# A change to a kernel

A Trainium2 kernel in raw Bass. Each change is traced through the code before it is run; then its result is given, and at the end why.

## The inputs

From the reference program:

~~~python
D_MODEL = 1024
BATCH = 1
SEQ = 256
DEPTH = 2
CHUNK = 64
PLE_DIM = 256
EPS = 1e-6
N_EVEN = (DEPTH + 1) // 2
N_ODD = DEPTH // 2
MIX_WIDTH = D_MODEL
A_HEADS = 8
A_HEAD_DIM = MIX_WIDTH // 2 // A_HEADS
A_WIDTH = A_HEADS * A_HEAD_DIM
GMLP_BLOCK = 128
B_WIDTH = MIX_WIDTH - A_WIDTH
CONV_W = 3
AB_IN = 2 * A_WIDTH + 3 * B_WIDTH
C_HEAD_DIM = 128
C_HEADS = D_MODEL // C_HEAD_DIM
C_WIDTH = C_HEADS * C_HEAD_DIM
D_FF = ((8 * D_MODEL // 3 + 127) // 128) * 128
N_EXPERTS = 8
TOP_K = 2
E_FF = 7 * D_MODEL // 2
kernel_name = "hybrid_gmlp_shortconv_hgrn2_moe_trunk"
_drawn_inputs = setup_inputs
def setup_inputs(seed: int = 0) -> dict:
    key = jax.random.key(seed)
    ks = iter(jax.random.split(key, 32))
    f32 = jnp.float32
    def nrm(shape, scale):
        return jax.random.normal(next(ks), shape, f32) * scale
    return {
        "x": nrm((BATCH, SEQ, D_MODEL), 1.0),
        "p": nrm((DEPTH, BATCH, SEQ, PLE_DIM), 1.0),
        "norm_g": 1.0 + nrm((DEPTH, 4, D_MODEL), 0.1),
        "w_in_ab": nrm((N_EVEN, D_MODEL, AB_IN), D_MODEL ** -0.5),
        "a_ln_g": 1.0 + nrm((N_EVEN, A_WIDTH), 0.1),
        "a_ln_b": nrm((N_EVEN, A_WIDTH), 0.1),
        "a_ws": nrm((N_EVEN, A_HEADS, GMLP_BLOCK, GMLP_BLOCK), GMLP_BLOCK ** -0.5),
        "a_bs": 1.0 + nrm((N_EVEN, A_HEADS, GMLP_BLOCK), 0.1),
        "b_conv": nrm((N_EVEN, CONV_W, B_WIDTH), CONV_W ** -0.5),
        "w_out_ab": nrm((N_EVEN, MIX_WIDTH, D_MODEL), MIX_WIDTH ** -0.5),
        "ffn_w_gu": nrm((N_EVEN, D_MODEL, 2 * D_FF), D_MODEL ** -0.5),
        "ffn_w_down": nrm((N_EVEN, D_FF, D_MODEL), D_FF ** -0.5),
        "w_in_c": nrm((N_ODD, D_MODEL, 4 * C_WIDTH), D_MODEL ** -0.5),
        "lb_param": nrm((DEPTH, C_WIDTH), 0.5),
        "c_onorm_g": 1.0 + nrm((N_ODD, C_WIDTH), 0.1),
        "w_out_c": nrm((N_ODD, C_WIDTH, D_MODEL), C_WIDTH ** -0.5),
        "w_router": nrm((N_ODD, D_MODEL, N_EXPERTS), D_MODEL ** -0.5),
        "b_router": nrm((N_ODD, N_EXPERTS), 0.01),
        "e_w_gu": nrm((N_ODD, N_EXPERTS, D_MODEL, 2 * E_FF), D_MODEL ** -0.5),
        "e_w_down": nrm((N_ODD, N_EXPERTS, E_FF, D_MODEL), E_FF ** -0.5),
        "ple_w_proj": nrm((DEPTH, PLE_DIM, D_MODEL), PLE_DIM ** -0.5),
        "ple_w_gate": nrm((DEPTH, D_MODEL, D_MODEL), D_MODEL ** -0.5),
    }
def setup_inputs(seed=0):
    import zlib
    import numpy as np
    out = dict(_drawn_inputs(seed))
    spreads = {}
    factors = {}
    for name, (base, spread) in spreads.items():
        noise = np.random.default_rng([zlib.crc32(name.encode()), seed]).standard_normal(out[name].shape)
        drawn = base * np.exp(spread * noise) if base else spread * noise
        out[name] = __import__('jax').numpy.asarray(drawn.astype(out[name].dtype))
    for name, factor in factors.items():
        out[name] = (out[name] * factor).astype(out[name].dtype)
    return out
~~~

## The kernel

This version passes the check below. Parts that the changes do not touch are left out, as marked.

~~~python
from contextlib import ExitStack
import concourse.bass as bass
from concourse import mybir
ALU = mybir.AluOpType
ACT = mybir.ActivationFunctionType
AXX = mybir.AxisListType.X
F32 = mybir.dt.float32
F32R = mybir.dt.float32r
BF16 = mybir.dt.bfloat16
I32 = mybir.dt.int32
U8 = mybir.dt.uint8
P = 128
# ... lines 13 to 19 left out
def trunk(nc, x_d, pT_d, columns_d, norm_g, w_in_ab, a_ln_g, a_ln_b, wsT_d, w_out_ab, ffn_w_gu,
# ... lines 21 to 23 left out
    T = SEQ // P
    KT = D // P
    HK = KT // 2
    FF = ffn_w_down.shape[1]
    FB = FF // 256
    E = e_w_down.shape[1]
    EF = e_w_down.shape[2]
    EU = EF // N
    ITEM = 6 * EU
    XTRA = T * P * 2 // (P + 1)
    ITEMS = E + XTRA
# ... lines 35 to 40 left out
    G_PLE0 = G_FFN + 3 * FB
    G_INC = G_PLE0 + 5
    G_OUTC = G_INC + 16
    G_MOE = G_OUTC + 4
    assert G_MOE % RING == 0 and ITEM % RING == 0 and G_MOE % RAW == 0
    with ExitStack() as ctx:
        def sb(name, shape, dt=F32):
            return ctx.enter_context(nc.sbuf_tensor(name, shape, dt))
        def sem(name):
            return ctx.enter_context(nc.semaphore(name))
# ... lines 51 to 63 left out
        before = sb("before", [P, P])
# ... lines 65 to 80 left out
        PS = ctx.enter_context(nc.psum_tensor("PS", [P, 8, N], F32))
# ... lines 82 to 118 left out
        acc = area(0, 2).rearrange("p (t n) -> p t n", t=T)
# ... lines 120 to 129 left out
        by_rank = spare[:, 66:66 + 2 * T].rearrange("p (k t) -> p k t", k=2)
# ... lines 131 to 134 left out
        x_full = [sem(f"x_full{t}") for t in range(T)]
        raw_full = [(sem(f"raw_full{i}a"), sem(f"raw_full{i}b")) for i in range(RING)]
        hi_done, lo_done, used = sem("hi_done"), sem("lo_done"), sem("used")
        gain_full, gain_free = sem("gain_full"), sem("gain_free")
        columns_full, router_full, ws_full, ln_full, p_full = (
            sem("columns_full"), sem("router_full"), sem("ws_full"), sem("ln_full"), sem("p_full"))
        consts, seg_in = sem("consts"), sem("seg_in")
        s_wsE, s_wr = sem("wsT_ready"), sem("wr_split")
        xT_psum, xT_act, xT_ready = sem("xT_psum"), sem("xT_act"), sem("xT_ready")
        xn_ready = sem("xn_ready")
        ss_ready, rstd_ready = sem("ss_ready"), sem("rstd_ready")
        y_squared = sem("y_squared")
        x_ready, y_half = sem("x_ready"), sem("y_half")
        v_gelu, vn_ready, xb_ready, c_ready, bg_ready, u_ready = (
            sem("v_gelu"), sem("vn_ready"), sem("xb_ready"), sem("c_ready"), sem("bg_ready"), sem("u_ready"))
        cT_psum, cT_ready, bgT_psum, yb_ready, gm_done, ya_ready = (
            sem("cT_psum"), sem("cT_ready"), sem("bgT_psum"), sem("yb_ready"), sem("gm_done"), sem("ya_ready"))
        yT_psum, ybT_ready, yb_act, ya_act, yaT_ready = sem("yT_psum"), sem("ybT_ready"), sem("yb_act"), sem("ya_act"), sem("yaT_ready")
        silu_done, h_ready, cur_step = sem("silu_done"), sem("h_ready"), sem("cur_step")
        hT_psum, hT_act, hT_ready = sem("hT_psum"), sem("hT_act"), sem("hT_ready")
        pT_act, pT_ready = sem("pT_act"), sem("pT_ready")
        gate_act = sem("gate_act")
        f_evac, q_evac, i_evac, g_evac = (
            sem("f_evac"), sem("q_evac"), sem("i_evac"), sem("g_evac"))
        fT_psum, fT_act, k_ready, qT_psum, qT_act = (
            sem("fT_psum"), sem("fT_act"), sem("k_ready"), sem("qT_psum"), sem("qT_act"))
        qk_ready, at_done = sem("qk_ready"), sem("at_done")
        o_done, o_sq, o_ready = sem("o_done"), sem("o_sq"), sem("o_ready")
        exp_ask, exp_done = sem("exp_ask"), sem("exp_done")
        lg_done, lg_max, lg_exp, sel_cnt, cnt_done, table_ready = (
            sem("lg_done"), sem("lg_max"), sem("lg_exp"), sem("sel_cnt"), sem("cnt_done"), sem("table_ready"))
        sel_ready, tsel_psum, selT_ready = sem("sel_ready"), sem("tsel_psum"), sem("selT_ready")
        gat_done, xg_act, xg_ready = sem("gathered"), sem("xg_act"), sem("xg_ready")
        ye_act, ye_ready, sc_done, acc_done = sem("ye_act"), sem("ye_ready"), sem("scattered"), sem("acc_done")
        x_stored, src_psum, src_ready, x_rows = sem("x_stored"), sem("src_psum"), sem("src_ready"), sem("x_rows")
# ... lines 170 to 175 stand in the diff
        def raw_slot(g):
            return g % RAW if g < G_MOE else g % RING
        def raw_part(g, s):
            k = raw_slot(g)
            return raw[:, k, s * HW:(s + 1) * HW] if k < RAW else more_raw[k - RAW][:, s * HW:(s + 1) * HW]
        def raw_count(g, turns):
            if g < G_MOE:
                return turns * (16 * RING // RAW) + 16 * (g // RAW + 1)
            return turns * 16 + 16 * ((g - G_MOE) // RING + 1 + (G_MOE // RAW if g % RING < RAW else 0))
        def tile_bank(t, final):
            return 4 - 3 * t if final else 4 + 2 * t
        embed_banks = ((0, 1, 2, 3), (0, 3, 6, 7))
        Y_OUT, Y_FFN, Y_PLE0, Y_OUTC, Y_MOE, Y_PLE1 = 0, 2, 5, 7, 9, 10
        ROOT = D ** -0.5
        assert ROOT == 2.0 ** -5
        def level_bank(n):
            return 4 + 2 * (n % 2)
        def x_count(stage, t, c):
            return 2 * (stage * T + t) + c + 1
        def rstd(n, t):
            return ss[:, 6 + t:7 + t] if n == 0 else lbc[:, 2, 2 * (n - 1) + t:2 * (n - 1) + t + 1]
        def y_rstd(t):
            return lbc[:, 2, 6 + t:7 + t]
        block = ctx.enter_context(nc.Block())
        @block.sync
        def _(sp):
# ... lines 202 to 227 left out
            with sp.Fori(0, (FB - 1) // 2) as it:
# ... lines 229 to 231 left out
            load_down(G_PLE0 - 1, FB - 1)
            def load_proj(layer, g, turns=0):
                load(g, ple_w_proj[layer].rearrange("(p r) n -> p (r n)", p=P), turns)
            def load_gate(layer, g, turns=0):
                for j in range(4):
                    load(g + j, ple_w_gate[4 * layer + j], turns)
# ... lines 238 to 249 left out
            def unit_gu(g, e, u, turns, first=False):
                for q in range(4):
                    if first and q == RAW:
                        sp.wait_ge(o_ready, T)
                    src = e_w_gu[bass.ds(e, 1), bass.ds(u * 4 + q, 1), :, :]
                    load(g + q, src.rearrange("e g p n -> p (e g n)"), turns, first and q < RAW)
# ... lines 256 to 259 left out
            def load_item(i, e, following):
                with sp.Fori(0, EU - 1) as u:
                    unit_gu(G_MOE + 4, e, u + 1, i * EU + u)
                    unit_down(G_MOE + 8, e, u, i * EU + u)
                if following is not None:
                    unit_gu(G_MOE + ITEM - 2, following, 0, i * EU)
# ... lines 266 to 269 left out
            unit_gu(G_MOE, 0, 0, 0, True)
# ... lines 271 to 274 left out
            last_item = sp.value_load(itab[0:1, 0:1], min_val=E - 1, max_val=ITEMS - 1)
            with sp.If(last_item > E - 1):
                with sp.Fori(E - 1, last_item) as i:
# ... lines 278 to 280 left out
            e = sp.value_load(itab[0:1, bass.ds(last_item - (E - 2), 1)], min_val=0, max_val=E - 1)
            load_item(last_item, e, None)
            load_gate(1, G_MOE + 1, last_item * EU + EU)
# ... lines 284 to 290 left out
        def _(pool):
            count = [0]
            def step(ins):
                count[0] += 1
                ins.then_inc(pool_step, 1)
                pool.wait_ge(pool_step, count[0])
# ... lines 297 to 331 left out
            last_item = pool.value_load(itab[0:1, 0:1], min_val=E - 1, max_val=ITEMS - 1)
            def write_rows(i):
                pool.wait_ge(dst_ready, i + 1)
                pool.wait_ge(y_evac, i + 1)
                pool.sem_inc(y_seen, 1)
                pool.indirect_dma_start(ybuf[:, :], bass.IndirectOffsetOnAxis(ap=dst, axis=0), yo,
                                        None).then_inc(rows_written, 16)
            with pool.Fori(0, last_item) as i:
                pool.wait_ge(src_ready, i + 1)
                pool.wait_ge(gat_done, i * 2 + 2)
                pool.sem_inc(y_seen, 1)
                pool.indirect_dma_start(xg_rows, None, xbuf[:, :], bass.IndirectOffsetOnAxis(ap=origin, axis=0)).then_inc(x_rows, 16)
                write_rows(i)
            write_rows(last_item)
            pool.wait_ge(rows_written, last_item * 16 + 16)
            pool.wait_ge(gat_done, last_item * 2 + 2)
            pool.sem_inc(y_seen, 1)
            pool.dma_start(acc, ybuf[0:SEQ, :].rearrange("(t p) n -> p t n", p=P)).then_inc(y_loaded, 16)
            pool.dma_start(xn[:, :, :], ybuf[SEQ:ROWS, :].rearrange("(t p) n -> p t n", p=P)).then_inc(y_loaded, 16)
        @block.tensor
        def _(pe):
# ... lines 353 to 358 left out
            def part(g, s, t, pair, h, first, last):
                for j in (2 * s, 2 * s + 1):
                    r = slice(j * N, (j + 1) * N)
                    tok = slice(t * P, (t + 1) * P)
                    m = split_matmul(PS[:, banks_of[pair][t], :], xT_hi[:, HK * h + j, tok], xT_lo[:, HK * h + j, tok],
                                     w_hi[:, g % RING, r], w_lo[:, g % RING, r],
                                     first and j == 0, last and j == HK - 1)
                return m
            def half_granule(g, pair, h, first, last, turns=0):
                for s in range(2):
                    pe.wait_ge(lo_done, turns * 2 * RING + (2 * g + s + 1))
                    for t in range(T):
                        m = part(g, s, t, pair, h, first, last)
                    m.then_inc(used, 1)
            def seg(g, pair, h, t, first, last, ready=None, closing=False, turns=0):
                if ready is not None:
                    pe.wait_ge(xT_ready, 2 * (ready + t) + h + 1)
                for s in range(2):
                    if t == 0:
                        pe.wait_ge(lo_done, turns * 2 * RING + (2 * g + s + 1))
                    m = part(g, s, t, pair, h, first, last)
                    if t == T - 1:
                        m.then_inc(used, 1)
                if closing and t == 0:
                    m.then_inc(y_half, 1)
            def tile_by_tile(granules, ready, turn=(), closing=False, turns=0):
                for t in range(T):
                    for g, pair, h, first, last in granules:
                        if g == granules[-1][0] and t < len(turn):
                            turn[t]()
                        seg(g, pair, h, t, first, last, ready, closing and last, turns)
# ... lines 390 to 474 left out
            def ffn_down(g, n, turns=0, first=False):
                pe.wait_ge(hT_ready, n)
                for r in range(2):
# ... lines 478 to 481 left out
                    m.then_inc(used, 1)
            def ffn_last(g, n):
                pe.wait_ge(hT_ready, n)
                pe.wait_ge(lo_done, 2 * g + 2)
                for t in range(T):
                    for c in range(2):
                        for r in range(2):
                            m = down_part(g, r, c, t, False, r == 1)
                            if t == T - 1 and c == 1:
                                m.then_inc(used, 1)
                        if not (t == T - 1 and c == 1):
                            m.then_inc(y_half, 1)
            def gu_seg(k, t):
                seg(G_FFN + k, k // 2, k % 2, t, k % 2 == 0, k % 2 == 1, T)
            for k in range(3):
                gu_seg(k, 0)
            turn_x(0, 1)
            gu_seg(3, 0)
            for k in range(3):
                gu_seg(k, 1)
            ffn_turn(1, 0)
            gu_seg(3, 1)
            ffn_down(G_FFN + 4, 1, 0, True)
            ffn_turn(2, 1)
            ffn_gu(G_FFN + 5, 2)
            ffn_down(G_FFN + 7, 2)
            ffn_turn(3, 2)
            with pe.Fori(0, (FB - 3) // 2) as it:
                for j in range(2):
                    ffn_gu(G_FFN + 8 + 3 * j, 3 + j, it)
                    ffn_down(G_FFN + 10 + 3 * j, 2 * it + (j + 3), it)
                    ffn_turn(2 * it + (j + 4), 3 + j)
            ffn_last(G_PLE0 - 1, FB)
            def proj_half(layer, g, kk, turns=0):
                pe.wait_ge(lo_done, turns * 2 * RING + (2 * g + kk + 1))
                for c in range(2):
                    for t in range(T):
                        a_hi, a_lo = (v[:, kk * T + t, :] for v in pT_split[layer])
                        w = slice(kk * D + c * N, kk * D + (c + 1) * N)
                        m = split_matmul(PS[:, embed_banks[layer][2 * c + t], :], a_hi, a_lo,
                                         w_hi[:, g % RING, w], w_lo[:, g % RING, w], kk == 0, kk == 1)
                m.then_inc(used, 1)
            def ple_gate(g, stage, xt, following, final, turns=0):
                pair = OUT_FINAL if final else OUT
                tile_by_tile([(g + j, pair + j // 2, j % 2, j % 2 == 0, j % 2 == 1) for j in range(4)],
                             xt, [lambda: turn_x(stage, 1, final)] + following, True, turns)
            pe.wait_ge(pT_ready, 1)
            proj_half(0, G_PLE0, 0)
            turn_x(1, 0)
            proj_half(0, G_PLE0, 1)
            ple_gate(G_PLE0 + 1, 1, 2 * T, [lambda: turn_x(2, 0)], False)
            def proj(n, evac=None):
                c, h = n // 2, n % 2
                if evac:
                    pe.wait_ge(*evac)
                half_granule(G_INC + n, c % 2, h, h == 0, h == 1)
            def turn_heads(src, signal):
                for hd in range(HEADS):
                    for t in range(T):
                        c = (hd % 2) * SEQ + t * P
                        m = pe.transpose(PS[:, 4 + hd // 2, c:c + P], src[:, t, hd * P:(hd + 1) * P], ident[:, :])
                    if hd % 2:
                        m.then_inc(signal, 1)
            def level(n):
                pe.wait_ge(qk_ready, n + 1)
                for hd in range(HEADS):
                    for t in range(T):
                        tok = slice(t * P, (t + 1) * P)
                        if n == 0:
                            c = (hd % 2) * SEQ + t * P
                            m = pe.matmul(PS[:, 4 + hd // 2, c:c + P], kT[:, hd, tok], qT[:, hd, tok],
# ... lines 553 to 634 left out
            pe.matmul(PS[:, 1, 2 * E:3 * E], ones[:, :], chosen[:, 1, :], start=False, stop=True,
                      skip_group_check=True).then_inc(cnt_done, 1)
            def gather(half):
                for k in range(HK * half, HK * (half + 1)):
                    for t in range(T):
                        m = pe.matmul(PS[:, 6 + half, (k % 4) * P:(k % 4 + 1) * P], xn[:, t, k * P:(k + 1) * P],
                                      sel[:, t, :], start=(t == 0), stop=(t == T - 1), skip_group_check=True)
                m.then_inc(gat_done, 1)
            def turn_sel():
                for t in range(T):
                    m = pe.transpose(PS[:, 3, t * P:(t + 1) * P], sel[:, t, :], ident[:, :])
                m.then_inc(tsel_psum, 1)
            def turn_src():
                for t in range(T):
                    m = pe.matmul(PS[:, 3, 1:2], sel[:, t, :], token[:, t:t + 1], start=(t == 0), stop=(t == T - 1),
                                  skip_group_check=True)
                m.then_inc(src_psum, 1)
            def turn_xg(n):
                pe.wait_ge(x_rows, n * 16)
                for k in range(KT):
                    m = pe.transpose(PS[:, 6 + k // HK, (k % HK) * P:(k % HK + 1) * P], xg_rows[:, k * P:(k + 1) * P], ident[:, :])
                    if k % HK == HK - 1:
                        m.then_inc(gat_done, 1)
            def turn_rows():
                pe.matmul(PS[:, 3, 0:1], ident[:, :], marks[:, 3:4], start=True, stop=False, skip_group_check=True)
                for t in range(T):
# ... lines 661 to 668 stand in the diff
                        for j in range(HK):
                            if j % 2 == 0:
                                pe.wait_ge(lo_done, turns * 2 * RING + (2 * (g + 2 * side + h) + j // 2 + 1))
                            r = slice(j * N, (j + 1) * N)
                            s = (g + 2 * side + h) % RING
                            m = split_matmul(PS[:, side, :], xT_hi[:, HK * h + j, 0:P], xT_lo[:, HK * h + j, 0:P],
                                             w_hi[:, s, r], w_lo[:, s, r], h == 0 and j == 0, h == 1 and j == HK - 1)
                            if j % 2:
                                m.then_inc(used, 1)
            def unit_turn(n):
                pe.wait_ge(h_ready, n)
                hv = hh.rearrange("p (j q r) -> p j r q", j=2, r=2)
                for j in range(2):
                    for r in range(2):
                        c = (j * 2 + r) * P
                        m = pe.transpose(PS[:, 2, c:c + P], hv[:, j, r, :], ident[:, :])
                m.then_inc(hT_psum, 1)
            def unit_down(g, n, last, turns, first=False):
                pe.wait_ge(hT_ready, n)
                for j in range(2):
                    for r in range(2):
                        pe.wait_ge(lo_done, turns * 2 * RING + (2 * (g + j) + r + 1))
                        for c in range(2):
                            a = slice((j * 2 + r) * P, (j * 2 + r + 1) * P)
                            w = slice(r * D + c * N, r * D + (c + 1) * N)
                            s = (g + j) % RING
                            m = split_matmul(PS[:, 4 + c, :], hT_hi[:, a], hT_lo[:, a],
                                             w_hi[:, s, w], w_lo[:, s, w], first and j == 0 and r == 0,
                                             last and j == 1 and r == 1)
                        m.then_inc(used, 1)
            def last_down(g, n, turns):
                pe.wait_ge(hT_ready, n)
                for j, r, c in ((0, 0, 0), (0, 0, 1), (0, 1, 0), (0, 1, 1), (1, 0, 0), (1, 1, 0), (1, 0, 1), (1, 1, 1)):
                    if c == 0:
                        pe.wait_ge(lo_done, turns * 2 * RING + (2 * (g + j) + r + 1))
                    a = slice((j * 2 + r) * P, (j * 2 + r + 1) * P)
                    w = slice(r * D + c * N, r * D + (c + 1) * N)
                    s = (g + j) % RING
                    m = split_matmul(PS[:, 4 + c, :], hT_hi[:, a], hT_lo[:, a], w_hi[:, s, w], w_lo[:, s, w],
                                     False, j == 1 and r == 1)
                    if c == 1:
                        m.then_inc(used, 1)
# ... lines 711 to 723 stand in the diff
                def unit(u):
                    unit_gu(G_MOE + 4, i * EU + u)
                    unit_down(G_MOE + 8, i * EU + u + (FB + 1), False, i * EU + u)
                    unit_turn(i * EU + u + (FB + 2))
                with pe.Fori(1, EU - 2) as u:
                    unit(u)
                if not last:
# ... lines 731 to 736 stand in the diff
                    pe.wait_ge(dst_ready, i + 2)
                    turn_rows()
                    unit_gu(G_MOE + ITEM - 2, i * EU, i * 2 + 4)
                    unit_down(G_MOE + ITEM + 2, i * EU + (FB + EU), True, i * EU)
            warm(6)
            pe.wait_ge(xn_ready, T)
            pe.wait_ge(sel_ready, 1)
            gather(0)
            gather(1)
            pe.wait_ge(cur_step, 1)
            turn_rows()
            warm(5)
            unit_gu(G_MOE, 0, 2)
            pe.wait_ge(table_ready, 1)
            last_item = pe.value_load(itab[0:1, 0:1], min_val=E - 1, max_val=ITEMS - 1)
            with pe.Fori(0, last_item) as i:
                item(i, False)
            item(last_item, True)
            for t, c in ((0, 0), (0, 1), (1, 0), (1, 1)):
                if t == 0:
                    pe.wait_ge(ye_ready, c + 1)
                o, q = PS[:, (4, 1)[t] + c, :], slice(HK * c, HK * (c + 1))
# ... lines 759 to 767 stand in the diff
                    if t == 0 and j == 2:
                        turn_x(4, 1, True)
                    seg(G_MOE + 1 + j, OUT_FINAL + j // 2, j % 2, t, j % 2 == 0, j % 2 == 1, 6 * T, j % 2 == 1,
                        last_item * EU + EU)
        @block.scalar
        def _(act):
            def hi(g, turns=0):
                for s in range(2):
                    part = slice(s * HW, (s + 1) * HW)
                    if g >= RING:
                        act.wait_ge(used, turns * 2 * RING + (2 * (g - RING) + s + 1))
                    act.wait_ge(raw_full[raw_slot(g)][s], raw_count(g, turns))
                    act.activation(w_hi[:, g % RING, part], raw_part(g, s), ACT.Copy).then_inc(hi_done, 1)
            def product(g, turns=0):
                act.wait_ge(used, turns * 2 * RING + 2 * g)
            def his(a, b):
                for g in range(a, b):
                    hi(g)
            def xT_half(t, n, v, b, final=False):
                act.wait_ge(xT_psum, 2 * T * n + 2 * t + b + 1)
                for j in range(HK):
                    kt, src = HK * b + j, PS[:, tile_bank(t, final) + b, j * P:(j + 1) * P]
                    m = act.activation(xT_hi[:, kt, t * P:(t + 1) * P], src, ACT.Copy,
                                       scale=1.0 if v is None else vcol[:, v + kt:v + kt + 1])
                m.then_inc(xT_act, 1)
            def xT(t, n, v, final=False):
                for b in range(2):
                    xT_half(t, n, v, b, final)
            def square_y(t, c, src):
                act.activation(junk[:, t * D + c * N:t * D + (c + 1) * N], src, ACT.Square, scale=ROOT,
# ... lines 798 to 800 left out
            def square_x(t):
                act.activation(junk[:, t * D:(t + 1) * D], x[:, t, :], ACT.Square, scale=ROOT,
                               accum_out=ss[:, 4 + t:5 + t]).then_inc(ss_ready, 1)
            def by_tile(dst, src, func, n, signal):
                act.wait_ge(rstd_ready, T * n + T)
                for t in range(T):
                    m = act.activation(dst[:, t, :], src[:, t, :], func, scale=rstd(n, t))
# ... lines 808 to 818 left out
            act.activation(wr_hi, wr[:, :, :], ACT.Copy).then_inc(s_wr, 1)
# ... lines 820 to 822 left out
            product(G_AB + 2)
            by_tile(av, PS[:, 0:2, :], ACT.Gelu_apprx_tanh, 0, v_gelu)
            his(7, 9)
            product(G_AB + 4)
            by_tile(xb, PS[:, 2:4, :], ACT.Copy, 0, xb_ready)
            his(9, 12)
            product(G_AB + 8)
            by_tile(bg, PS[:, 6:8, :], ACT.Copy, 0, bg_ready)
            act.wait_ge(cT_psum, 1)
            act.activation(cT[:, :, 2:SEQ + 2], PS[:, 2:4, :].rearrange("p b (k s) -> p (b k) s", k=2),
                           ACT.Copy).then_inc(cT_ready, 1)
            his(12, 14)
            product(G_AB + 10)
            act.wait_ge(ybT_ready, 1)
            act.activation(xT_hi[:, HK:KT, :], ybT, ACT.Copy).then_inc(yb_act, 1)
            by_tile(uu, PS[:, 0:2, :], ACT.Gelu_apprx_tanh, 0, u_ready)
            act.wait_ge(yT_psum, 1)
            act.activation(xT_hi[:, 0:HK, :], PS[:, 0:2, :].rearrange("p b (k s) -> p (b k) s", k=2),
                           ACT.Copy).then_inc(ya_act, 1)
# ... lines 842 to 847 left out
            for c in range(2):
                product(G_OUT + 3 + c)
# ... lines 850 to 854 left out
            def silu(b):
                for t in range(T):
                    m = act.activation(sg[:, t * 256:(t + 1) * 256], PS[:, 2 * (b % 2) + t, 0:256], ACT.Silu,
                                       scale=rstd(1, t))
                m.then_inc(silu_done, 1)
            def hT(n, b):
                act.wait_ge(hT_psum, n)
                act.activation(hT_hi[:, :], PS[:, b, :], ACT.Copy).then_inc(hT_act, 1)
            product(G_FFN + 2)
# ... lines 864 to 867 left out
            product(G_FFN + 4)
# ... lines 869 to 873 left out
            product(G_FFN + 7)
# ... lines 875 to 877 left out
            with act.Fori(0, (FB - 3) // 2) as it:
                for j in range(2):
                    hi(27 + 3 * j, it)
                    hi(28 + 3 * j, it)
                    product(G_FFN + 10 + 3 * j, it)
# ... lines 883 to 885 left out
            def pT(n):
                act.wait_ge(p_full, 16 * n)
                act.activation(pT_split[n - 1][0], pT_in.rearrange("p (k c) -> p k c", c=P), ACT.Copy).then_inc(pT_act, 1)
            def gate(t, c, final=False):
                act.activation(embeds[1 if final else 0][:, t, c, :], PS[:, tile_bank(t, final) + c, :], ACT.Sigmoid).then_inc(gate_act, 1)
            product(G_PLE0 - 2)
            pT(1)
# ... lines 893 to 897 left out
            product(G_PLE0)
# ... lines 899 to 901 left out
            product(G_PLE0 + 1)
            xT(1, 2, None)
            his(52, 54)
            for t in range(T):
                if t:
                    his(54, 56)
                for c in range(2):
                    if t == 0:
                        act.wait_ge(y_half, Y_PLE0 + c + 1)
                    else:
                        product(G_PLE0 + 3 + 2 * c)
# ... lines 913 to 917 left out
            product(G_INC + 2)
            by_tile(f_nat[:, :, 0:N], PS[:, 0:2, :], ACT.Copy, 2, f_evac)
            his(59, 61)
            product(G_INC + 4)
            by_tile(f_nat[:, :, N:D], PS[:, 2:4, :], ACT.Copy, 2, f_evac)
            his(61, 62)
            product(G_INC + 6)
            by_tile(q_nat[:, :, 0:N], PS[:, 0:2, :], ACT.Copy, 2, q_evac)
# ... lines 926 to 930 left out
            product(G_INC + 8)
            by_tile(q_nat[:, :, N:D], PS[:, 2:4, :], ACT.Copy, 2, q_evac)
# ... lines 933 to 937 left out
            product(G_INC + 10)
            by_tile(iv[:, :, 0:N], PS[:, 0:2, :], ACT.Copy, 2, i_evac)
            his(66, 68)
            product(G_INC + 12)
            by_tile(iv[:, :, N:D], PS[:, 2:4, :], ACT.Copy, 2, i_evac)
            his(68, 70)
            product(G_INC + 14)
# ... lines 945 to 947 left out
            product(G_INC + 16)
# ... lines 949 to 955 left out
            def scale_x(t):
                act.wait_ge(rstd_ready, 3 * T + t + 1)
                act.activation(xn[:, t, :], x[:, t, :], ACT.Copy, scale=rstd(3, t)).then_inc(xn_ready, 1)
# ... lines 959 to 965 left out
            for c in range(2):
                product(G_OUTC + 2 + 2 * c)
# ... lines 968 to 977 left out
            def xg(n):
                for b in range(2):
                    act.wait_ge(gat_done, n * 2 + (b - 1))
                    for j in range(HK):
                        k = HK * b + j
                        m = act.activation(xT_hi[:, k, 0:P], PS[:, 6 + b, j * P:(j + 1) * P], ACT.Copy,
                                           scale=vcol[:, V_N12 + k:V_N12 + k + 1])
                    m.then_inc(xg_act, 1)
            def unit_silu():
                act.activation(sg, PS[:, 0, :], ACT.Silu).then_inc(silu_done, 1)
            act.activation(sg[:, 0:1], ones[:, 0:1], ACT.Silu)
            xg(1)
            hi(77)
            def output(g, turns):
                product(g, turns)
                act.activation(yo, PS[:, 4:6, :].rearrange("p b n -> p (b n)"), ACT.Copy).then_inc(y_evac, 1)
            def item(i, last):
                product(G_MOE + 2, i * EU)
                unit_silu()
                hi(G_MOE + 7, i * EU)
                output(G_MOE + 4, i * EU)
                hT(i * EU + (FB + 1), 2)
                hi(G_MOE + 8, i * EU)
                hi(G_MOE + 9, i * EU)
                if last:
                    act.wait_ge(tsel_psum, 1)
                    act.activation(selT[:, :, :], PS[:, 3, 0:T * P].rearrange("p (t c) -> p t c", t=T),
                                   ACT.Copy).then_inc(selT_ready, 1)
                def unit(u, end):
                    for q in (10, 11, 12):
# ... lines 1008 to 1013 stand in the diff
                    hi(G_MOE + 13, i * EU + u)
                    hi(G_MOE + 14, i * EU + u)
                    hT(i * EU + u + (FB + 2), 2)
# ... lines 1017 to 1030 stand in the diff
                item(i, False)
            item(last_item, True)
            ended = last_item * EU + EU
            for c in range(2):
                if c == 0:
                    act.wait_ge(y_half, Y_MOE + 1)
                else:
                    product(G_MOE, ended)
                act.activation(ye_hi[:, HK * c:HK * (c + 1), :],
                               PS[:, 4 + c, :].rearrange("p (k c) -> p k c", k=HK), ACT.Copy).then_inc(ye_act, 1)
            def square_acc(t):
                for c in range(2):
                    act.wait_ge(acc_done, T + 2 * t + c + 1)
                    square_y(t, c, acc[:, t, c * N:(c + 1) * N])
            square_acc(0)
            hi(G_MOE + 4, ended)
            xT_half(0, 6, None, 0, True)
            product(G_MOE + 1, ended)
            xT_half(0, 6, None, 1, True)
            square_acc(1)
            for c in range(2):
                act.wait_ge(y_half, Y_PLE1 + c + 1)
                gate(0, c, True)
                if c == 0:
                    xT(1, 6, None, True)
            for c in range(2):
                product(G_MOE + 3 + 2 * c, ended)
                gate(1, c, True)
        @block.vector
        def _(dve):
# ... lines 1061 to 1066 left out
            def step(ins):
                emit(ins)
                settle()
# ... lines 1070 to 1094 left out
            def norm_x(n, t):
# ... lines 1096 to 1098 left out
                dve.sem_inc(rstd_ready, 1)
            def weigh_y(t, c, gains, src):
# ... lines 1101 to 1103 left out
                if t == T - 1 and c == 1 and gains < 5:
                    settle()
                    dve.sem_inc(gain_free, 1)
# ... lines 1107 to 1118 left out
            def xT_half(t, n, v, b, final=False):
                dve.wait_ge(xT_act, 2 * T * n + 2 * t + b + 1)
                for j in range(HK):
                    kt, src = HK * b + j, PS[:, tile_bank(t, final) + b, j * P:(j + 1) * P]
                    dst, up = xT_lo[:, kt, t * P:(t + 1) * P], xT_hi[:, kt, t * P:(t + 1) * P].bitcast(F32)
                    if v is None:
# ... lines 1125 to 1146 left out
            dve.sem_inc(exp_ask, 1)
# ... lines 1148 to 1185 left out
            dve.wait_ge(used, 2 * (G_AB + 6))
# ... lines 1187 to 1214 left out
            dve.sem_inc(ybT_ready, 1)
# ... lines 1216 to 1238 left out
            for c in range(2):
                dve.wait_ge(used, 2 * (G_OUT + 3 + c))
# ... lines 1241 to 1247 left out
            def hidden(n, b):
                dve.wait_ge(silu_done, n)
# ... lines 1250 to 1267 left out
            with dve.Fori(0, (FB - 3) // 2) as it:
# ... lines 1269 to 1274 left out
            def pT(n):
                dve.wait_ge(pT_act, n)
                up, low = pT_split[n - 1]
                dve.tensor_tensor(low, pT_in.rearrange("p (k c) -> p k c", c=P), up.bitcast(F32),
                                  ALU.subtract).then_inc(pT_ready, 1)
# ... lines 1280 to 1287 left out
            pT(1)
# ... lines 1289 to 1295 left out
            dve.wait_ge(used, 2 * G_PLE0)
# ... lines 1297 to 1318 left out
            dve.sem_inc(qk_ready, 1)
# ... lines 1320 to 1338 left out
            dve.sem_inc(qk_ready, 1)
            lo(64)
            for lv in range(1, 8):
# ... lines 1342 to 1350 left out
                dve.sem_inc(qk_ready, 1)
# ... lines 1352 to 1358 left out
            dve.sem_inc(qk_ready, 1)
            dve.wait_ge(g_evac, 2)
            dve.wait_ge(gain_full, 48)
            for t in range(T):
                step(dve.tensor_tensor(gg[:, t, :], gg[:, t, :], gain[:, :], ALU.mult))
                if t == T - 1:
                    dve.sem_inc(gain_free, 1)
# ... lines 1366 to 1387 left out
            for c in range(2):
                dve.wait_ge(used, 2 * (G_OUTC + 2 + 2 * c))
# ... lines 1390 to 1423 left out
            dve.sem_inc(lg_max, 1)
# ... lines 1425 to 1432 left out
            dve.sem_inc(sel_cnt, 1)
# ... lines 1434 to 1480 left out
            which = rt[:, 192:192 + XTRA * E].rearrange("p (j e) -> p j e", j=XTRA)
            named = rt[:, 192 + XTRA * E:192 + 2 * XTRA * E].rearrange("p (j e) -> p j e", j=XTRA)
            moved = rt[:, 128:128 + XTRA * T * E].rearrange("p (j t e) -> p j t e", j=XTRA, t=T)
            every = [P, XTRA, T, E]
            step(dve.tensor_tensor(pair, later, by_col(over), ALU.mult))
            emit(dve.tensor_reduce(place, pair, AXX, ALU.add))
            step(dve.tensor_reduce(head[:, 0:1], over, AXX, ALU.add))
            emit(dve.tensor_scalar(head[:, 0:1], head[:, 0:1], float(E - 1), None, ALU.add))
            emit(dve.memset(head[:, 1:2], float(E - 1)))
            step(dve.tensor_tensor(which, place.unsqueeze(1).broadcast_to([P, XTRA, E]),
                                   iota_c[:, 0:XTRA].unsqueeze(2).broadcast_to([P, XTRA, E]), ALU.is_equal))
            step(dve.tensor_tensor(which, which, over.unsqueeze(1).broadcast_to([P, XTRA, E]), ALU.mult))
            emit(dve.tensor_tensor(named, which, iota_c[:, 0:E].unsqueeze(1).broadcast_to([P, XTRA, E]), ALU.mult))
            further = row[:, :, E + 1:E + 1 + XTRA]
            for v, extra in ((slot.rearrange(tE, t=T), tab[:, 0, :, E + 1:E + 1 + XTRA]),
                             (gates.rearrange(tE, t=T), tab[:, 1, :, E + 1:E + 1 + XTRA]), (rows, further)):
                step(dve.tensor_tensor(moved, v.unsqueeze(1).broadcast_to(every),
                                       which.unsqueeze(2).broadcast_to(every), ALU.mult))
                step(dve.tensor_reduce(extra.rearrange("p t j -> p j t"), moved, AXX, ALU.add))
            emit(dve.tensor_scalar(further, further, float(P), None, ALU.add))
            emit(dve.tensor_reduce(head[:, 2:2 + XTRA], named, AXX, ALU.add))
            step(dve.tensor_scalar(tab[:, 0, :, E + 1:E + 1 + XTRA], tab[:, 0, :, E + 1:E + 1 + XTRA], -float(P), None, ALU.add))
            dve.tensor_copy(itab[0:1, 0:2 + XTRA], head[0:1, :]).then_inc(table_ready, 1)
            dve.wait_ge(table_ready, 1)
            last_item = dve.value_load(itab[0:1, 0:1], min_val=E - 1, max_val=ITEMS - 1)
            lo(77)
# ... lines 1507 to 1513 stand in the diff
                step(dve.tensor_tensor(part_gate, gates, rank, ALU.mult))
# ... lines 1515 to 1523 stand in the diff
            def item(i, last):
                unit_hidden(i * EU + (FB + 1))
                lo(G_MOE + 7, i * EU)
                hT(i * EU + (FB + 1), 2)
                if not last:
                    dve.wait_ge(src_psum, i + 1)
                    dve.tensor_copy(origin, PS[:, 3, 1:2]).then_inc(src_ready, 1)
                lo(G_MOE + 8, i * EU)
                lo(G_MOE + 9, i * EU)
                def unit(u, end):
# ... lines 1534 to 1539 stand in the diff
                        dve.wait_ge(rows_written, i * 16 + 16)
                        dve.tensor_copy(dst, PS[:, 3, 0:1]).then_inc(dst_ready, 1)
                    lo(G_MOE + 13, i * EU + u)
# ... lines 1543 to 1558 stand in the diff
                dve.wait_ge(cur_step, i + 2)
                compare()
                item(i, False)
            item(last_item, True)
            for c in range(2):
                dve.wait_ge(ye_act, c + 1)
                dve.tensor_tensor(ye_lo[:, HK * c:HK * (c + 1), :], PS[:, 4 + c, :].rearrange("p (k c) -> p k c", k=HK),
                                  ye_hi[:, HK * c:HK * (c + 1), :].bitcast(F32), ALU.subtract).then_inc(ye_ready, 1)
            def add_acc(t):
                for c in range(2):
                    dve.wait_ge(sc_done, 2 * t + c + 1)
                    part = acc[:, t, c * N:(c + 1) * N]
                    dve.scalar_tensor_tensor(out=part, in0=PS[:, (4, 1)[t] + c, :], scalar=cur[:, 0, t:t + 1], in1=part,
                                             op0=ALU.mult, op1=ALU.add).then_inc(acc_done, 1)
            def weigh_acc(t):
                for c in range(2):
                    dve.wait_ge(acc_done, T + 2 * t + c + 1)
                    weigh_y(t, c, 5, acc[:, t, c * N:(c + 1) * N])
            add_acc(0)
            weigh_acc(0)
            stats_y(3, 0)
            add_y(4, 0)
            add_acc(1)
            xT(0, 6, None, True)
            weigh_acc(1)
            stats_y(3, 1)
            add_y(4, 1)
            lo(G_MOE + 4, last_item * EU + EU)
# ... lines 1587 to 1593 left out
_LAID_OUT = ["x", "pT", "columns", "norm_g", "w_in_ab", "a_ln_g", "a_ln_b", "a_wsT", "w_out_ab", "ffn_w_gu",
             "ffn_w_down", "w_in_c", "c_onorm_g", "w_out_c", "w_router", "b_router", "e_w_gu", "e_w_down",
             "ple_w_proj", "ple_w_gate"]
def granules(w, sides=1, columns=512):
    n, rows, m = w.shape
    w = w.reshape(n, 2, 4, P, sides, m // sides // columns, columns)
    w = w.transpose(0, 5, 1, 3, 2, 4, 6)
    return w.reshape(n, 2 * m // sides // columns, P, 4 * sides * columns)
# ... lines 1602 to 1606 left out
def kernel(**inputs):
# ... lines 1608 to 1619 left out
    data["pT"] = data["p"][:, 0].reshape(2, -1, P, 2).transpose(0, 2, 3, 1).reshape(2, P, -1)
# ... lines 1621 to 1631 left out
~~~

## The check

Each version is built for the chip and then run in the instruction-level simulator with its race detector on. The run must end, and the outputs must be finite and agree with the reference within bounds. A version can fail by a data race, a semaphore race, a deadlock, NaN or inf, wrong values, a read of memory that it has not written, or a refusal by the build. The simulator fills memory that was never written with NaN and refuses most reads of bytes that still belong to an earlier tile.

## Change 1, to the kernel above

~~~diff
--- before.py
+++ after.py
@@ -170,6 +170,7 @@
         rows_zero, rows_psum, dst_ready, y_evac, rows_written, y_loaded, y_seen = (
             sem("rows_zero"), sem("rows_psum"), sem("dst_ready"), sem("y_evac"), sem("rows_written"), sem("y_loaded"),
             sem("y_seen"))
+        rank_ready, acc_scaled = sem("rank_ready"), sem("acc_scaled")
         dve_step, pool_step = sem("dve_step"), sem("pool_step")
         stored = sem("stored")
         more_raw = [area(k, 2) for k in (2, 5, 7)]
@@ -661,8 +662,8 @@
                     m = pe.matmul(PS[:, 3, 0:1], sel[:, t, :], cur[:, 1, t:t + 1], start=False, stop=(t == T - 1),
                                   skip_group_check=True)
                 m.then_inc(rows_psum, 1)
-            def unit_gu(g, turns, tokens=None):
-                for side in range(2):
+            def unit_gu(g, turns, tokens=None, sides=(0, 1)):
+                for side in sides:
                     for h in range(2):
                         if tokens is not None and side == 0:
                             pe.wait_ge(xg_ready, tokens + (h - 1))
@@ -711,13 +712,15 @@
                     elif j == 1 and r == 1:
                         m.then_inc(y_half, 1)
             def item(i, last):
+                pe.wait_ge(silu_done, i * EU + (FB + 1))
+                unit_gu(G_MOE + 4, i * EU, None, (0,))
                 unit_turn(i * EU + (FB + 1))
                 if last:
                     turn_sel()
                 else:
                     pe.wait_ge(sel_ready, i + 2)
                     turn_src()
-                unit_gu(G_MOE + 4, i * EU)
+                unit_gu(G_MOE + 4, i * EU, None, (1,))
                 pe.wait_ge(y_evac, i + 1)
                 unit_down(G_MOE + 8, i * EU + (FB + 1), False, i * EU, True)
                 unit_turn(i * EU + (FB + 2))
@@ -731,6 +734,8 @@
                     turn_xg(i + 1)
                 unit(EU - 2)
                 if last:
+                    pe.wait_ge(pT_ready, 2)
+                    proj_half(1, G_MOE, 0, i * EU + EU)
                     pe.wait_ge(selT_ready, 1)
                     last_down(G_MOE + ITEM - 2, i * EU + (FB + EU), i * EU)
                 else:
@@ -759,9 +764,7 @@
                 pe.matmul(o, selT[:, t, :], ye_hi[:, q, :], start=True, stop=False, skip_group_check=True)
                 pe.matmul(o, selT[:, t, :], ye_lo[:, q, :], start=False, stop=True,
                           skip_group_check=True).then_inc(sc_done, 1)
-            pe.wait_ge(pT_ready, 2)
-            for kk in range(2):
-                proj_half(1, G_MOE, kk, last_item * EU + EU)
+            proj_half(1, G_MOE, 1, last_item * EU + EU)
             turn_x(4, 0, True)
             for t in range(T):
                 for j in range(4):
@@ -1008,6 +1011,8 @@
                         hi(G_MOE + q, i * EU + u)
                     product(G_MOE + 8, i * EU + u)
                     unit_silu()
+                    if last and end is None:
+                        pT(2)
                     if end:
                         xg(i + 2)
                         act.wait_ge(rows_written, i * 16 + 16)
@@ -1017,14 +1022,16 @@
                     hi(G_MOE + 15, i * EU + u)
                 with act.Fori(0, EU - 2) as u:
                     unit(u, False)
-                unit(EU - 2, not last)
                 if last:
-                    pT(2)
-                else:
+                    act.wait_ge(rank_ready, 1)
+                    act.wait_ge(y_loaded, 32)
+                    for t in range(T):
+                        act.activation(acc[:, t, :], acc[:, t, :], ACT.Copy, scale=by_rank[:, 0, t:t + 1]).then_inc(acc_scaled, 1)
+                unit(EU - 2, None if last else True)
+                if not last:
                     for q in (4, 5, 6):
                         hi(G_MOE + ITEM + q, i * EU)
             hi(G_MOE + 6)
-            product(G_MOE + 4)
             act.wait_ge(table_ready, 1)
             last_item = act.value_load(itab[0:1, 0:1], min_val=E - 1, max_val=ITEMS - 1)
             with act.Fori(0, last_item) as i:
@@ -1507,7 +1514,7 @@
             def unit_hidden(n):
                 dve.wait_ge(silu_done, n)
                 dve.tensor_tensor(hh, sg, PS[:, 1, :], ALU.mult).then_inc(h_ready, 1)
-            def add_rows():
+            def rank_gates():
                 dve.wait_ge(rows_psum, last_item + 1)
                 dve.wait_ge(dst_ready, last_item + 1)
                 emit(dve.tensor_copy(cur[:, 0, :].unsqueeze(2), tab[:, 1, :, bass.ds(last_item + 1, 1)]))
@@ -1515,9 +1522,10 @@
                 step(dve.tensor_reduce(by_rank[:, 1, :], part_gate.rearrange(tE, t=T), AXX, ALU.add))
                 step(dve.tensor_tensor(part_gate, gates, part_gate, ALU.subtract))
                 step(dve.tensor_reduce(by_rank[:, 0, :], part_gate.rearrange(tE, t=T), AXX, ALU.add))
-                dve.wait_ge(y_loaded, 32)
+                dve.sem_inc(rank_ready, 1)
+            def add_rows():
                 for t in range(T):
-                    step(dve.tensor_scalar(acc[:, t, :], acc[:, t, :], by_rank[:, 0, t:t + 1], None, ALU.mult))
+                    dve.wait_ge(acc_scaled, t + 1)
                     dve.scalar_tensor_tensor(out=acc[:, t, :], in0=xn[:, t, :], scalar=by_rank[:, 1, t:t + 1],
                                              in1=acc[:, t, :], op0=ALU.mult, op1=ALU.add).then_inc(acc_done, 1)
                 dve.wait_ge(acc_done, T)
@@ -1534,6 +1542,8 @@
                     for q in (10, 11, 12):
                         lo(G_MOE + q, i * EU + u)
                     unit_hidden(i * EU + u + (FB + 2))
+                    if last and end is None:
+                        pT(2)
                     if end:
                         xg(i + 2)
                         dve.wait_ge(rows_psum, i + 1)
@@ -1543,16 +1553,18 @@
                     lo(G_MOE + 14, i * EU + u)
                     hT(i * EU + u + (FB + 2), 2)
                     lo(G_MOE + 15, i * EU + u)
+                if last:
+                    rank_gates()
                 with dve.Fori(0, EU - 2) as u:
                     unit(u, False)
-                unit(EU - 2, not last)
                 if last:
-                    pT(2)
                     add_rows()
-                else:
+                unit(EU - 2, None if last else True)
+                if not last:
                     for q in (4, 5, 6):
                         lo(G_MOE + ITEM + q, i * EU)
             lo(G_MOE + 6)
+            dve.wait_ge(used, 2 * (G_MOE + 4))
             with dve.Fori(0, last_item) as i:
                 dve.wait_ge(rows_psum, i + 1)
                 select(i + 2)
~~~

### Trace

1. Hunks in order.
 - Semaphores `rank_ready` and `acc_scaled` are added.
 - PE `unit_gu` takes `sides`; side s writes PSUM bank s.
 - PE `item` waits `silu_done`, runs side 0 before `unit_turn`, side 1 after.
 - PE last item: `proj_half(1, G_MOE, 0, ...)` moves ahead of `last_down`; it touches banks 0 and 3 or 6 and 7, `lo_done`, `used`.
 - PE tail: only the kk=1 half of the projection stays.
 - ACT `unit`: `pT(2)` moves inside the last unit; ACT scales `acc` by `by_rank[:, 0]`; the pre-loop `product(G_MOE + 4)` goes.
 - DVE: `add_rows` is split into `rank_gates` and `add_rows`; `pT(2)` moves; a wait on `used` is added before the loop.

2. Constants. D=1024, T=2, FB=2816/256=11, EU=3584/512=7, ITEM=42. A turn adds `2 * RING` and covers two FFN blocks of three granules, so RING=6. G_OUT=10, G_FFN=14, G_PLE0=47, G_INC=52, G_OUTC=68, G_MOE=72, which divides by 6 and agrees with `hi(77)` = G_MOE+5. Granules below are relative to G_MOE of the last item.

3. Does the split `unit_gu` overwrite bank 0 while ACT reads it? Item i waits `silu_done >= i*7+12`. The FFN gives 11 counts and each item gives 1+6=7, so the wait names exactly the item's first silu. Bank 1 is read by `unit_hidden`, whose `h_ready` is awaited in `unit_turn` before side 1. Both are closed.

4. Can the early side 0 hang? It needs granules 4 and 5 in `lo_done`. For item 0, `lo(77)` precedes the loop. For later items `lo(G_MOE + ITEM + q)` with q=4,5,6 ends the previous item. Side 1 needs 6 and 7; 7 follows `unit_hidden`, which needs the silu and not the transpose. No cycle arises.

5. Removed `product(G_MOE + 4)` on ACT. Its threshold meant that granules 0..3 were finished. In item 0, `product(G_MOE + 2, 0)` now releases the silu after side 0 (granules 0 and 1), which is all that bank 0 needs. DVE reads bank 1, and `dve.wait_ge(used, 2 * (G_MOE + 4))` covers side 1. ACT's read of banks 4 and 5 keeps `product(G_MOE + 4, i * EU)` inside `output`. Closed.

6. New ACT scaling. The pool DMAs write `acc` and `xn`, and `y_loaded >= 32` covers both. `by_rank` is written in `rank_gates` by settled steps before `rank_ready`. ACT with a per-partition fp32 scale pointer is an operand form that the Trainium skill's ScalarE page allows. DVE waits `acc_scaled >= 1`, then `>= 2`, before each tile, and `xn` was loaded under the same 32 that ACT awaited. `rank_gates` needs `rows_psum >= last_item+1` and `dst_ready >= last_item+1`, both from earlier PE, DVE and Pool work. Pool's final load needs `y_evac` of the last item, given by `output` at the item's start. No hang is found.

7. Early `proj_half` and its banks. Layer 1 uses `embed_banks[1] = (0, 3, 6, 7)`. Bank 0 was read by the last silu, and `unit_turn` waited the resulting `h_ready`. Bank 3 was read into `selT` by ACT before `pT(2)`, and `pT_ready >= 2` follows that later ACT instruction; ScalarE is strict FIFO per the Trainium skill. Banks 6 and 7 were last read by `xg` of an earlier item. Its weights are granule 42: `hi` and `lo` of G_MOE+12 with u=5 is 72+42 plus the item's turns, before the last `unit_hidden`. Available.

8. What does moving it do to `used`? Consumers count it as if granules finished in numeric order. After unit 5, with gu 34..37 and down 38..39, the relative count is 2*40 = 80. Formerly `last_down` on granules 40 and 41 gave four increments to 84, then the projection gave 85 and 86. Now `proj_half` kk=0 ends in `m.then_inc(used, 1)`, giving 81 first.

9. Run `last_down` by hand, bank 4+c:
 - (0,0,0) no increment on used; (0,0,1) gives 82.
 - (0,1,0); (0,1,1) gives 83.
 - (1,0,0); (1,1,0) raises `y_half`.
 - (1,0,1) gives 84.
 - (1,1,1), still accumulating into bank 5, gives 85.

10. Who waits for 84? ACT after the last item, c=1: `product(G_MOE, ended)` is `used >= ended*12 + 2*72`, and `ended = last_item * EU + EU`, so relative to the item it is 7*12 = 84. That line is unchanged. It then copies `PS[:, 4 + c, :]`, bank 5, to `ye_hi`. At 84 the matmuls of (1,1,1) have not been signalled.

11. Does another edge order it? The c=0 wait is on `y_half` `Y_MOE + 1`, raised at (1,1,0), earlier still. ACT's own order adds nothing about PE. `selT_ready` points from ACT to PE. `pT_ready` was met before `last_down`. No printed line orders the final bank-5 matmuls before this read. The ACT copy of bank 4 may take long enough to hide it, but duration is not an edge. DVE's `ye_lo` read waits only `ye_act`, so it inherits the hole.

12. By the Trainium skill's PSUM page, a TensorE write and a ScalarE read in the same bank and quadrant need a guard, and a collision raises an error. All 128 partitions of bank 5 are on both sides here.

13. Other readers of the shifted count. `hi(G_MOE + 4, ended)` asks for 81 and 82 and overwrites slot 4, but it comes after `square_acc(0)`, hence after `sc_done` and `last_down`. `hi` of 43..45 asks for at most 80. `product(G_MOE + 1, ended)` asks for 86, reached after kk=1. These hold.

14. Weighing: the gate, scale and bank hand-offs close, and no cycle or illegal operand shows. The `used` count reaches 84 one increment early on every schedule, leaving ACT's bank-5 read unordered against PE's last accumulation. Values may even come out right by timing, but the race detector should report this pair first.

Verdict before the run: it fails with a data race (chance of passing: 5 in 100).

### Result

The version failed with a data race.

~~~text
PsumBankConflict: PSUM bank conflict (core 0): Activation READ(PS) and the earlier PE WRITE(PS) both use PSUM bank 5, partitions 0-31, and nothing orders them: the earlier instruction is PE instruction #6572 and engine Activation is only synchronized with PE instructions through #6569.
Prior Instruction I-4303 :  PE Matmult out=[dt.float32@PS_set+2560:[[4096, 128], [1, 512]]] in=[dt.float32r@w_lo_set+11776:[[12288, 128], [1, 512]], dt.float32r@hT_hi_set+384:[[512, 128], [1, 128]]] start_tensor_calc=False stop_tensor_calc=True tile_size=(128, 128) tile_position=(0, 0)  update:S[used]++1
Current Instruction I-5693 : ACT Activation wait:S[used]>=R[Activation_tmp_5690] out=[dt.float32r@xT_hi_set+1152:[[2048, 128], [256, 4], [1, 128]]] in=[dt.float32@PS_set+2560:[[4096, 128], [1, 512]], 0, 1, 0] func=ActivationFunctionType.Copy  update:S[ye_act]++1
~~~

## Trying a fix

Steps 8 to 11 found this fault. Activation's `product(G_MOE, ended)` accepts relative count 84, given at PE #6569, while #6572 still writes bank 5. The bank-5 copy needs 85, so its own wait takes one more increment; the early `proj_half` stays.

~~~diff
--- before.py
+++ after.py
@@ -1043,5 +1043,5 @@
                     act.wait_ge(y_half, Y_MOE + 1)
                 else:
-                    product(G_MOE, ended)
+                    act.wait_ge(used, ended * 2 * RING + 2 * G_MOE + 1)
                 act.activation(ye_hi[:, HK * c:HK * (c + 1), :],
                                PS[:, 4 + c, :].rearrange("p (k c) -> p k c", k=HK), ACT.Copy).then_inc(ye_act, 1)
~~~

Count 85 is attached to the last matmul of `last_down`, so the copy into `ye_hi`, and `ye_lo` behind it, follow all writes to bank 5. It comes before any PE wait on `ye_ready`, so no cycle forms. Count 86 still ends the second projection half, and the later waits for 86 and beyond keep their meaning. The remaining risk is a second race around the earlier `pT(2)` or `acc` scaling, where memory placements are not printed. Chance of passing: 88 in 100.

The patched version passed the check.

The run confirms that waiting for 85 removes the reported conflict and shows no second fault; the patched version was not run on a chip. The patch cures the fault: the bank-5 copy waits for the matmul that it reads behind, and the projection half stays early. No other printed wait needs mending, though `used` stays one ahead of its granule meaning through `last_down`.

## Why change 1 failed

`used` is one running count, and a threshold on it names an instruction only through the order in which PE issues its increments. The early projection half inserts one of its own, so every increment of `last_down` arrives at a value one higher. A reader whose threshold falls in that stretch has to count it too, unless another edge already orders it, as one does for `hi(G_MOE + 4, ended)` in step 13.

Before the change the projection stood after `last_down`. The same threshold then meant that both down granules were complete, which protected the copy of bank 5.

The rule comes from the code and the message. On a chip the output could be spoiled by the bank collision that step 12 names or by an incomplete sum; this was not run.

The trace in hindsight. Steps 8 to 11 decided it and hold. The thresholds of step 13 (81, 82, 80, 86) agree with the code on a recount. One detail of step 1 is false: a half of the projection does not touch banks 0 and 3 or 6 and 7. `proj_half` loops over both c and t, so each half writes all four of `embed_banks[1]`, banks 0, 3, 6 and 7, as step 7 takes it; the verdict does not rest on it. The result settles step 11's doubt whether another edge orders the last bank-5 matmuls: the message finds none. Step 11 also saw that DVE's `ye_lo` read, behind `ye_act` only, inherits the hole; the patched wait closes it too. The gate, scale and bank hand-offs closed in steps 3 to 7 stand unchanged in the patched version, which passed.

To carry over. When work that increments a shared progress count is moved ahead of other work on that count, recount every unchanged threshold met after the new place and name the instruction that now reaches it.
